# A transformer block with retention, differential attention and a convolved feed-forward layer

A Trainium2 kernel in Tile, and a series of changes to it. Each change is traced through the code, then its result is given.

The kernel normalises and modulates 1024 latent rows and 256 context rows, projects them, runs four retention heads and four differential-attention heads, and ends with a convolved feed-forward layer and a final norm. Large products run on TensorE as three passes over operands split into a high and a low F32R part; ScalarE and VectorE make most of the splits and move results out of PSUM, while Pool takes powers and some elementwise work. In the first block, `xs0` and `xs1` hold the eight row tiles, `square`, `power` and `scale` normalise them, and `latents` transposes them into `hT`, while `part_products` accumulates four output tiles in PSUM. Tile derives waits from the program order of reads and writes, and `in_order(begin)` adds order edges within PE, DVE, Activation and SP for that block.

## The inputs

The reference program's inputs, by name, type and shape:

~~~text
x: float32 [1, 1024, 1024]
c: float32 [1, 1024]
ctx: float32 [1, 256, 1024]
c_ctx: float32 [1024]
w_mod: float32 [1, 1024, 6144]
b_mod: float32 [1, 6144]
norm1_g: float32 [1, 1024]
w_in: float32 [1, 1024, 3584]
ret_decay_logit: float32 [1, 2, 4]
ret_gn_g: float32 [1, 2, 512]
diff_lambda: float32 [1, 4, 64]
diff_subln_g: float32 [1, 512]
w_out: float32 [1, 1024, 1024]
norm2_g: float32 [1, 1024]
w_up: float32 [1, 1024, 5632]
conv_w: float32 [1, 3, 5632]
conv_b: float32 [1, 5632]
w_down: float32 [1, 2816, 1024]
final_g: float32 [1024]
~~~

## The kernel

This version passes the check below. Parts that the changes do not touch are left out, as marked.

~~~python
import itertools
from contextlib import ExitStack, nullcontext
import concourse.bass as bass
import concourse.tile as tile
from concourse import mybir
from concourse._compat import with_exitstack
F32 = mybir.dt.float32
F32R = mybir.dt.float32r
BF16 = mybir.dt.bfloat16
AF = mybir.ActivationFunctionType
ALU = mybir.AluOpType
AX = mybir.AxisListType
PSUM = bass.MemoryType.PSUM
DRAM = bass.MemoryType.DRAM
P = 128
D = 1024
KD = D // P
L = 1024
NT = L // P
LC = 256
NTC = LC // P
LK = LC + L
NKT = LK // P
H = 4
DFF = 2816
NF = DFF // P
EPS = 1e-6
GN_EPS = 1e-5
LAMBDA_INIT = 0.2
RET_SCALE = 128.0 ** -0.5
DIFF_SCALE = 64.0 ** -0.5
COL_C = 0
COL_BMOD = 16
COL_N1 = 64
COL_N2 = 72
COL_SUB = 80
COL_CW = 84
COL_CB = COL_CW + 132
NCOLS = COL_CB + 44
SQP = float(P) ** 0.5
K_ID = 0
K_REL = K_ID + P
K_Q = K_REL + 2 * H * P
K_M = K_Q + 2 * H * P
K_K = K_M + 2 * P
NCONST = K_K + 2 * H
R_BMOD = 0
R_GN = 6144
R_FG = R_GN + 1024
R_DEC = R_FG + 1024
R_LAM = R_DEC + 8
TAIL = 3
EARLY = ("S1", "M1", "S0", "M0", "E1", "E0", "R", "C")
OPS = dict(S="scores", M="least", E="exp", R="ratio", C="combine", T="turn", K="turned", V="values", O="out", Q="square", f="rstd", n="norm", Y="final", h="high", l="low")
TAU = dict(S0=0.6383, M0=1.1607, E0=1.3358, S1=0.0000, M1=0.2496, E1=0.5394, R=1.5264, C=1.9075, T0=2.7282, K0=2.9894, T1=2.0034, K1=2.3845, T2=2.5020, K2=2.8031, V0=3.2166, V1=3.3979, V2=3.4379, O=3.5960, Q=3.7453, f=4.1465, n=4.3243, Y=4.9985, h=5.1177, l=5.1770)
FORCE = (mybir.EngineType.PE, mybir.EngineType.DVE, mybir.EngineType.Activation, mybir.EngineType.SP)
def r32(ap):
    return ap.bitcast(F32)
# ... lines 59 to 75 left out
):
    nc = tc.nc
    mm = nc.tensor.matmul
    kp = ctx.enter_context(tc.tile_pool(name="kp", bufs=1))
    edge = ctx.enter_context(tc.tile_pool(name="edge", bufs=1, side="right"))
    dr = ctx.enter_context(tc.tile_pool(name="dr", bufs=1, space=DRAM))
    cl = kp.tile([P, NCOLS], F32, name="cl")
    nc.sync.dma_start(out=cl, in_=cols)
    def pad(pool, n):
        nc.vector.memset(pool.tile([P, n // 4], F32, name="pad", bufs=1), 0.0)
    pad(kp, 96)
    pad(edge, 224)
    ident = kp.tile([P, P], F32, name="ident")
    nc.sync.dma_start(out=ident, in_=consts[:, K_ID : K_ID + P])
    mhalf = kp.tile([P, 32], F32, name="mhalf")
    nc.vector.memset(mhalf, -0.5)
    ones = kp.tile([P, P], F32, name="ones")
    nc.vector.memset(ones, 1.0)
    def rsqrt(out_ap, in_ap, mul, eps, n):
        nc.vector.tensor_scalar(out=out_ap, in0=in_ap, scalar1=mul, scalar2=eps, op0=ALU.mult, op1=ALU.add)
        nc.gpsimd.tensor_tensor(out=out_ap, in0=out_ap, in1=mhalf[:, :n], op=ALU.pow)
    def in_order(start):
        last = {}
        for ins in nc.cur_bb.bb.instructions[start:]:
            if ins.engine not in FORCE:
                continue
            if ins.engine in last:
                tc.add_manual_dep(ins, last[ins.engine].name, mybir.DependencyInfo(mybir.DependencyClass.NoSync, mybir.DependencyReason.DATA), reason="order")
            last[ins.engine] = ins
    def passes(ps, lt, rt, first, last, more=False):
        lh, ll = lt
        rh, rl = rt
        mm(ps, lh, rh, start=first, stop=False, skip_group_check=more)
        mm(ps, lh, rl, start=False, stop=False, skip_group_check=more)
        mm(ps, ll, rh, start=False, stop=last, skip_group_check=more)
    rqk_d = [dr.tile([P, 2, L], F32, name=f"rqk{h}") for h in range(H)]
    kvg_d = [dr.tile([P, H, 3, 2, P], F32, name=f"kvg{g}") for g in range(NKT // 2)]
    g1_d = dr.tile([P, D], F32, name="g1d")
    g2_d = dr.tile([P, D], F32, name="g2d")
    dq_d = [dr.tile([64, 2, 2, L], F32, name=f"dq{h}") for h in range(H)]
    dk_d = [dr.tile([64, 2, 2, LK], F32, name=f"dk{h}") for h in range(H)]
    dv_d = dr.tile([LK, 512], F32, name="dvd")
    x1_d = [dr.tile([P, D], F32, name=f"x1d{t}") for t in range(NT)]
    M = NF // 2
    a_d = [[dr.tile([P, 2, 512], F32, name=f"ad{i}_{m}") for m in range(M)] for i in range(3)]
    a_d.append([dr.tile([P, 2, 512], F32, name=f"ad3_{m}") for m in range((M + 1) // 2)])
    yr_d = [dr.tile([P, 2, H, 512], F32, name=f"yrd{i}") for i in range(2)]
    m2 = kp.tile([P, 2, KD], F32, name="m2")
    nlam = kp.tile([P, 1], F32, name="nlam")
    subg = kp.tile([P, H], F32, name="subg")
    aload = ctx.enter_context(ExitStack())
    with ExitStack() as p1:
        pctx = p1.enter_context(ExitStack())
        first = ExitStack()
        xr = first.enter_context(tc.tile_pool(name="xr", bufs=1, side="right"))
        hp = p1.enter_context(tc.tile_pool(name="hp", bufs=1))
        psx = p1.enter_context(ExitStack())
        pst = psx.enter_context(tc.tile_pool(name="pst1", bufs=3, space=PSUM, side="right"))
        psl = p1.enter_context(ExitStack())
        ps_a = psl.enter_context(tc.tile_pool(name="psa1", bufs=2, space=PSUM))
        psbS = psx.enter_context(ExitStack())
        ps_b = psbS.enter_context(tc.tile_pool(name="psb1", bufs=3, space=PSUM))
        banks = dict(mm=itertools.cycle([ps_b] * 3 + [ps_a] * 2))
        def mm_tile(name):
            return next(banks["mm"]).tile([P, 512], F32, name=name, tag="mm")
        def tr_tile(shape, name):
            return next(banks["tr"]).tile(shape, F32, name=name, tag="tr")
        ev = p1.enter_context(tc.tile_pool(name="ev", bufs=2))
        wp = p1.enter_context(tc.tile_pool(name="wp", bufs=5))
        hT = [[hp.tile([P, KD, 512], F32R, name=f"hT{a}{i}") for i in range(2)] for a in range(2)]
        xs0 = [xr.tile([P, D], F32, name=f"xs{t}") for t in range(4)]
        for t in range(4):
            nc.scalar.dma_start(out=xs0[t], in_=x[t * P : (t + 1) * P, :])
        cT = []
        sm = hp.tile([P, 16], F32, name="sm")
        mcol = hp.tile([P, KD, 2, 2], F32, name="mcol")
        csil = hp.tile([P, KD, 2], F32, name="csil")
        nc.scalar.activation(csil.rearrange("p k t -> p (k t)"), cl[:, COL_C : COL_C + 16], AF.Silu)
        def split_slice(src, pool):
            raw = wr.tile([P, 2, 512], F32, name="raw")
            nc.sync.dma_start(out=raw, in_=src)
            whi = pool.tile([P, 2, 512], F32R, name="whi")
            wlo = pool.tile([P, 2, 512], F32R, name="wlo")
# ... lines 159 to 161 left out
        def stream_parts(b):
            sl = []
            def more():
                kk = len(sl)
                sl.append(split_slice(w_in[b][:, 2 * kk : 2 * kk + 2, :], m2p if (b, kk) in ((5, 1), (2, 3)) else wp))
            def get(k, c0, c1):
                return tuple(t[:, k % 2, c0:c1] for t in sl[k // 2])
            return get, more
        def stream_block(b):
            get, more = stream_parts(b)
            for _ in range(KD // 2):
                more()
            return get
        rp = p1.enter_context(tc.tile_pool(name="rp", bufs=1))
        late = p1.enter_context(ExitStack())
        wr = late.enter_context(tc.tile_pool(name="wr", bufs=2))
        def lat_lhs(t, k):
            return tuple(hT[a][t // 4][:, k, (t % 4) * P : (t % 4 + 1) * P] for a in range(2))
        def ctx_lhs(t, k):
            return tuple(cT[a][:, k, t * P : (t + 1) * P] for a in range(2))
        def load_rope(kind):
            rtab = [rp.tile([P, 2, 512], F32, name=f"rtab{i}") for i in range(2)]
            for i in range(2):
                nc.sync.dma_start(out=rtab[i], in_=rope[:, kind, :, i * 512 : (i + 1) * 512])
            return rtab
        def load_kv(h, g, nm, s0):
            kv = rt.tile([P, 2, 2, P], F32, name=nm, bufs=3 + (s0 == 0))
            nc.sync.dma_start(out=kv, in_=kvg_d[g][:, h, s0 : s0 + 2])
            return kv
        def kvg_row(s):
            return lambda c: kvg_d[c // 2][:, :, s, c % 2, :]
        def dv_row(c):
            return dv_d[c * P : (c + 1) * P, :].rearrange("p (h e) -> p h e", h=H)
        class Pair:
            def __init__(self, n):
                self.h, self.g = divmod(n, NT // 2)
                self.qk = rt.tile([P, 2, 2, P], F32, name="qk")
                nc.sync.dma_start(out=self.qk, in_=rqk_d[self.h][:, :, 2 * self.g * P : (2 * self.g + 2) * P].rearrange("p i (s l) -> p i s l", s=2))
            def score(self):
# ... lines 201 to 203 left out
                self.qq = rt.tile(over, F32, name="qq")
                nc.gpsimd.tensor_tensor(out=self.qq, in0=self.qk[:, 0].unsqueeze(2).to_broadcast(over), in1=qd[:, self.h].unsqueeze(1).to_broadcast(over), op=ALU.mult)
                pc = tr_tile([P, 2, P], "pc2")
                for s in range(2):
                    mm(pc[:, s, :], self.qk[:, 1, s, :], self.qk[:, 0, s, :], start=True, stop=True)
                self.sc = rt.tile(over, F32, name="sc")
                nc.vector.tensor_tensor(out=self.sc, in0=pc.unsqueeze(2).to_broadcast(over), in1=dec[:, self.h].unsqueeze(1).to_broadcast(over), op=ALU.mult)
# ... lines 211 to 216 left out
            def squares(self):
                self.o = rt.tile([P, 2, 2, P], F32, name="o")
                nc.scalar.copy(self.o, self.po)
                jk = rt.tile([P, P], BF16, name="jk")
                self.ss = rt.tile([P, 4], F32, name="ss")
# ... lines 222 to 225 left out
            def gate(self):
# ... lines 227 to 229 left out
                self.y = rt.tile([P, 2, P], F32, name="y")
                nc.gpsimd.tensor_tensor(out=self.y, in0=self.o[:, :, 0, :], in1=self.o[:, :, 1, :], op=ALU.add)
                last_y[:] = [nc.gpsimd.tensor_tensor(out=self.y, in0=self.y, in1=self.sg, op=ALU.mult)]
            def turn(self):
# ... lines 234 to 236 left out
                yr = rt.tile([P, 2, 2, P], F32R, name="yr", bufs=1)
# ... lines 238 to 242 left out
        def states(heads):
# ... lines 244 to 248 left out
            def load_until(n):
                for i in range(len(kvs), min(n, len(seq))):
                    h, d, g, _ = seq[i]
                    kvs.append(kvs[-1] if g == 0 and d == 1 else load_kv(h, g, "kvs", 0))
            def scaled_keys(i):
                h, d = seq[i][:2]
                ks = rt.tile([P, 2, P], F32, name="ks")
                nc.scalar.activation(ks, kvs[i][:, 0], AF.Copy, scale=kd[:, h, d : d + 1])
                return ks
# ... lines 258 to 260 left out
            for i, (h, d, g, cs) in enumerate(seq):
                if i % len(one) == 0:
                    states_at[h] = [rt.tile([P, NT, P], F32, name=f"S{e}") for e in range(2)]
# ... lines 264 to 314 left out
        def tick():
            side["due"] += side["rate"]
            while side["due"] >= 1.0:
                side["due"] -= 1.0
                next(side["g"], None)
        def beside(g, rate, due=0.0):
            for _ in side["g"]:
                pass
            side.update(g=g, rate=rate, due=due)
        def natural(wget, lhs, tiles, finish):
            for t in tiles:
                pt = mm_tile("pn")
                for k in range(KD):
                    passes(pt, lhs(t, k), wget(k, 0, 512), k == 0, k == KD - 1)
                    tick()
                finish(t, pt)
        def store_to(dst, func=AF.Copy, scale=1.0, c0=0, center=False):
            def fin(t, pt):
                st = ev.tile([P, 4, P], F32, name="st")
                nc.scalar.activation(st.rearrange("p h e -> p (h e)"), pt, func, scale=scale)
                if center:
                    mu = ev.tile([P, 32], F32, name="mu")[:, 0:4]
                    nc.vector.tensor_reduce(out=mu, in_=st, axis=AX.X, op=ALU.add)
                    nc.vector.tensor_scalar(out=mu, in0=mu, scalar1=1.0 / P, scalar2=None, op0=ALU.mult)
                    nc.vector.tensor_tensor(out=st, in0=st, in1=mu.unsqueeze(2).to_broadcast([P, 4, P]), op=ALU.subtract)
                nc.sync.dma_start(out=dst(c0 + t), in_=st)
            return fin
        def split_store(src, dst):
            n = src.shape[-1]
            hl = ev.tile([P, 2, 512], F32R, name="xhl")
# ... lines 345 to 347 left out
        def rotated(pt, dst, rtab, blk, scale, col0, h, hf):
            xa = ev.tile([P, 512], F32, name="xa")
            xb = ev.tile([P, 512], F32, name="xb")
# ... lines 351 to 362 left out
        def natural_copy(xa, h, hf):
            pk = pst.tile([P, 4, P], F32, name="pk", tag="tr")
            for i in range(4):
                nc.tensor.transpose(pk[:, i, :], xa[:, i * P : (i + 1) * P], ident)
            st = ev.tile([P, 4, P], F32, name="st")
            nc.scalar.copy(st, pk)
            for i in range(2):
                nc.sync.dma_start(out=kvg_d[1 + 2 * hf + i][:, h, 0], in_=st[:, 2 * i : 2 * i + 2, :])
        def transposed(wget, dst, rtab, blk, scale, col0, order, nat=False):
            todo = None
            for h, hf in order:
# ... lines 374 to 383 left out
        def modulations2():
            def load(n):
                wt = m2p.tile([P, D], F32, name="wm2", bufs=4)
                tc.keep_in_program_order(nc.sync.dma_start(out=wt, in_=w_mod2[n // KD, n % KD]))
                return wt
            wts, acc, done = [], None, None
            for n in range(4 * KD + 3):
# ... lines 391 to 393 left out
                if k == 0 and n >= 3:
                    done, acc = acc, m2p.tile([P, D], F32, name="macc", bufs=2)
# ... lines 396 to 405 left out
        def turned_sums(i, acc):
            if i in (0, 3):
                dst = g1_d if i == 0 else g2_d
                for n in range(2):
                    pg = pst.tile([P, 512], F32, name="pg", tag="tr")
                    mm(pg, ones, acc[:, n * 512 : (n + 1) * 512], start=True, stop=True)
                    st = ev.tile([P, 512], F32, name="st")
                    nc.scalar.copy(st, pg)
                    nc.sync.dma_start(out=dst[:, n * 512 : (n + 1) * 512], in_=st)
            else:
                pg = pst.tile([P, KD, 2], F32, name="pg2", tag="tr")
# ... lines 417 to 425 left out
        with ExitStack() as p0:
            xp = p0.enter_context(tc.tile_pool(name="xp", bufs=1))
            cz = xp.tile([P, KD, 32], F32, name="cz")
            nc.gpsimd.memset(cz, 0.0)
            nc.vector.tensor_copy(cz[:, :, 0:2], csil)
            fold = xp.tile([P, 2], F32, name="fold")
# ... lines 432 to 434 left out
            bsc = xp.tile([P, KD], F32, name="bsc", bufs=7)
            nc.vector.tensor_scalar(out=bsc, in0=cl[:, COL_BMOD + 8 : COL_BMOD + 16], scalar1=1.0, scalar2=None, op0=ALU.add)
            def mod_load(d, q):
                wt = xp.tile([P, 4, 2 * P], F32, name="wt", bufs=5)
                nc.sync.dma_start(out=wt, in_=w_mod[d][:, 4 * q : 4 * q + 4, :])
                wts[d, q] = wt
            def mod_part(d, q):
                wt = wts.pop((d, q))
                for g in range(4):
                    mm(mods[32 * g : 32 * g + 32, d % 2], cz[:, 4 * q + g, :], wt[:, g, :], start=(q == 0), stop=(q == 1))
            def mod_row(d):
                rws[d] = xp.tile([P, 2 * P], F32, name="rw", bufs=2)
                nc.scalar.copy(rws[d], mods[:, d % 2])
            def mod_sums(d):
                rw = rws.pop(d)
                pm = pst.tile([P, 2, 2], F32, name="pm", tag="tr")
                for j in range(2):
                    mm(pm[:, j, :], rw[:, j * P : (j + 1) * P], fold, start=True, stop=True)
                nc.vector.tensor_scalar(out=mcol[:, d, 1, :], in0=pm[:, 1, :], scalar1=bsc[:, d : d + 1], scalar2=cl[:, COL_N1 + d : COL_N1 + d + 1], op0=ALU.add, op1=ALU.mult)
                nc.vector.tensor_scalar(out=mcol[:, d, 0, :], in0=pm[:, 0, :], scalar1=cl[:, COL_BMOD + d : COL_BMOD + d + 1], scalar2=None, op0=ALU.add)
            def square(xt, col):
                sq = xp.tile([P, D], BF16, name="sq", bufs=1)
                nc.scalar.activation(sq, xt, AF.Square, accum_out=sm[:, col : col + 1])
            def power(col):
                rsqrt(sm[:, col : col + 1], sm[:, col : col + 1], 1.0 / D, EPS, 1)
            def scale(xt, col, c0=0, c1=D):
                nc.vector.tensor_scalar(out=xt[:, c0:c1], in0=xt[:, c0:c1], scalar1=sm[:, col : col + 1], scalar2=None, op0=ALU.mult)
            def modulate(tiles, d, who, hi, lo):
                n = len(tiles) * P
                pt = pst.tile([P, 512], F32, name="pt", tag="tr")
                for i, t in enumerate(tiles):
                    nc.tensor.transpose(pt[:, i * P : (i + 1) * P], t[:, d * P : (d + 1) * P], ident)
                sh = mcol[:, d, 0, who : who + 1]
                a = mcol[:, d, 1, who : who + 1]
                nc.scalar.activation(hi, pt[:, :n], AF.Identity, scale=a, bias=sh)
                tmp = xp.tile([P, 512], F32, name="tmp", bufs=2)
                nc.vector.tensor_scalar(out=tmp[:, :n], in0=pt[:, :n], scalar1=a, scalar2=sh, op0=ALU.mult, op1=ALU.add)
                eng = nc.gpsimd if d % 2 else nc.vector
                eng.tensor_tensor(out=lo, in0=tmp[:, :n], in1=r32(hi), op=ALU.subtract)
            mods, wts, rws = mm_tile("pr").rearrange("p (a b) -> p a b", a=2), {}, {}
            part = [mm_tile("pn") for _ in range(4)]
            sl, raws, xc = [], [], []
            xs1 = [xp.tile([P, D], F32, name=f"xs1_{t}") for t in range(4)]
            def wget(k, c0, c1):
                return tuple(t[:, k % 2, c0:c1] for t in sl[k // 2])
            def w_load(kk, n=1):
                raws.append(wr.tile([P, 2, 512], F32, name="raw"))
                for i in range(0, 2, 2 // n):
                    nc.sync.dma_start(out=raws[-1][:, i : i + 2 // n], in_=w_in[6][:, 2 * kk + i : 2 * kk + i + 2 // n, :])
            def w_split(i0=0, i1=2):
                if i0 == 0:
                    sl.append(tuple(wp.tile([P, 2, 512], F32R, name=nm) for nm in ("whi", "wlo")))
                hi, lo = (t[:, i0:i1] for t in sl[-1])
                raw = raws[len(sl) - 1][:, i0:i1]
                nc.scalar.copy(hi, raw)
                nc.vector.tensor_tensor(out=lo, in0=raw, in1=r32(hi), op=ALU.subtract)
            def load_row(t):
                nc.sync.dma_start(out=xs1[t - 4], in_=x[t * P : (t + 1) * P, :])
            def latents(half, d):
                modulate((xs0, xs1)[half], d, 0, hT[0][half][:, d, :], hT[1][half][:, d, :])
            def context(d):
                modulate(xc, d, 1, cT[0][:, d, :], cT[1][:, d, :])
            def part_products(ts, k):
                if k > 0:
                    for t in ts:
                        passes(part[t], lat_lhs(t, k), wget(k, 0, 512), False, k == KD - 1)
                    return
                hi, lo = wget(k, 0, 512)
                for t in ts:
                    mm(part[t], lat_lhs(t, k)[0], hi, start=True, stop=False)
                    mm(part[t], lat_lhs(t, k)[0], lo, start=False, stop=False)
                for t in ts:
                    mm(part[t], lat_lhs(t, k)[1], hi, start=False, stop=False)
            def turn_over(n):
                for _ in range(n):
                    mm(part[3][:, :P], ones, ones, start=True, stop=True)
            store = store_to(dv_row, c0=NTC)
            begin = len(nc.cur_bb.bb.instructions)
            mod_load(0, 0)
            mod_load(0, 1)
            w_load(0, 2)
            for q in range(2):
                mod_load(1, q)
            mod_load(2, 0)
            turn_over(4)
            mod_part(0, 0)
            turn_over(4)
            square(xs0[0], 2)
            square(xs0[1], 3)
            power(2)
            power(3)
            scale(xs0[0], 2)
            square(xs0[2], 4)
            mod_part(0, 1)
            mod_load(2, 1)
            w_load(1)
            turn_over(2)
            mod_row(0)
            power(4)
            scale(xs0[1], 3)
            square(xs0[3], 5)
            mod_sums(0)
            turn_over(8)
            scale(xs0[2], 4)
            power(5)
            w_split(0, 1)
            scale(xs0[3], 5, 0, 2 * P)
            latents(0, 0)
            mod_part(1, 0)
            mod_part(1, 1)
            mod_row(1)
            mod_load(3, 0)
            mod_load(3, 1)
            scale(xs0[3], 5, 2 * P, D)
            w_split(1, 2)
            for k in range(KD):
                part_products((0, 1), k)
                if k == 0:
                    mod_sums(1)
                    latents(0, 1)
                if k < 2:
                    for q in range(2):
                        mod_part(k + 2, q)
                    mod_row(k + 2)
                if k == 5:
                    scale(xs1[2], 8)
                    scale(xs1[3], 9)
                if k >= 6:
                    latents(1, 4 * (k - 6))
                    latents(1, 4 * (k - 6) + 1)
                if 0 < k < 5:
                    load_row(k + 3)
# ... lines 567 to 573 left out
                if k + 2 < KD:
                    mod_sums(k + 2)
                    latents(0, k + 2)
                    if 0 < k < 5:
                        for q in range(2):
# ... lines 579 to 582 left out
                if k == 3:
                    square(xs1[0], 6)
                    square(xs1[1], 7)
                    power(6)
                    power(7)
                if k == 4:
                    scale(xs1[0], 6)
                    scale(xs1[1], 7)
                    square(xs1[2], 8)
                    square(xs1[3], 9)
                    power(8)
                    power(9)
                if k == 5:
                    first.close()
                    cp = pctx.enter_context(tc.tile_pool(name="cp", bufs=1, side="right"))
                    cT.extend(cp.tile([P, KD, LC], F32R, name=f"cT{a}") for a in range(2))
                    for t in range(NTC):
                        xc.append(xp.tile([P, D], F32, name="xc", tag="wt", bufs=5))
                        nc.sync.dma_start(out=xc[t], in_=ctxt[t * P : (t + 1) * P, :])
                if k >= 6:
                    latents(1, 4 * (k - 6) + 2)
                    latents(1, 4 * (k - 6) + 3)
            rtab = load_rope(1)
            for t in range(2):
                store(t, part[t])
            def between(t, k):
                if (t, k) == (4, 1):
                    for i in (2, 3):
                        store(i, part[i])
                if t == 4 and k in (3, 5):
                    i = (k - 3) // 2
                    square(xc[i], i)
                    power(i)
                if t == 4 and k in (5, 7):
                    i = (k - 5) // 2
                    scale(xc[i], i)
                if t == 5 and k % 2:
                    context(k - 1)
                    context(k)
            for t in (4, 5):
                pt = mm_tile("pn")
                for k in range(KD):
                    passes(pt, lat_lhs(t, k), wget(k, 0, 512), k == 0, k == KD - 1)
                    between(t, k)
                store(t, pt)
            in_order(begin)
        rc = late.enter_context(tc.tile_pool(name="rc", bufs=1))
        gn = rc.tile([P, 2, 512], F32, name="gn")
        lg = rc.tile([P, 8], F32, name="lg")
        dec = rc.tile([P, H, 2, P], F32, name="dec")
        qd = rc.tile([P, H, 2, P], F32, name="qd")
        kd = rc.tile([P, H, 2], F32, name="kd")
        cd = rc.tile([P, 8], F32, name="cd")
        geps = rc.tile([P, 1], F32, name="geps")
        nc.vector.memset(geps, GN_EPS * P)
        m2p = m2c.enter_context(tc.tile_pool(name="m2p", bufs=1))
        pad(m2p, 128)
        natural(wget, lat_lhs, range(6, NT), store)
        natural(wget, ctx_lhs, range(NTC), store_to(dv_row))
        wg = stream_block(5)
        beside(modulations2(), 37 / 156)
        transposed(wg, dk_d, rtab, 32, 1.0, LC, by_head[:1])
        for h in range(H):
            pt = mm_tile("pc")
            for k in range(KD):
                passes(pt[:, :LC], wg(k, h * P, (h + 1) * P), tuple(cT[a][:, k, :] for a in range(2)), k == 0, k == KD - 1)
            split_store(pt[:, :LC], dk_d[h][:, :, :, 0:LC])
        transposed(wg, dk_d, rtab, 32, 1.0, LC, by_head[1:])
        with tc.tile_pool(name="rc0", bufs=1) as r0:
            lp = r0.tile([P, 4, 64], F32, name="lp")
            nc.sync.dma_start(out=lp.rearrange("p a b -> p (a b)"), in_=rows[0, R_LAM : R_LAM + 256].partition_broadcast(P))
            nc.sync.dma_start(out=lg, in_=rows[0, R_DEC : R_DEC + 8].partition_broadcast(P))
            mk = r0.tile([P, 2, P], F32, name="mk")
            for dst, c0, n in ((dec, K_REL, H * 2 * P), (qd, K_Q, H * 2 * P), (mk, K_M, 2 * P)):
                nc.sync.dma_start(out=dst, in_=consts[:, c0 : c0 + n].rearrange("p (h d l) -> p h d l", d=2, l=P) if dst is not mk else consts[:, c0 : c0 + n].rearrange("p (d l) -> p d l", d=2))
            nc.sync.dma_start(out=kd, in_=consts[:, K_K : K_K + 2 * H].rearrange("p (h d) -> p h d", d=2))
            nc.sync.dma_start(out=gn, in_=rows[0, R_GN : R_GN + 1024].rearrange("(d e) -> d e", d=2).partition_broadcast(P))
            lpm = r0.tile([P, 2, 64], F32, name="lpm")
            nc.vector.tensor_tensor(out=lpm, in0=lp[:, 0:4:2, :], in1=lp[:, 1:4:2, :], op=ALU.mult)
            ls = r0.tile([P, 2], F32, name="ls")
# ... lines 663 to 666 left out
            ez = r0.tile([P, 8], F32, name="ez")
            zz = r0.tile([P, 8], F32, name="zz")
            z2 = r0.tile([P, 8], F32, name="z2")
            acc = r0.tile([P, 8], F32, name="acc")
# ... lines 671 to 693 left out
        wg = stream_block(2)
        natural(wg, ctx_lhs, range(NTC), store_to(kvg_row(1), center=True))
        natural(wg, lat_lhs, range(NT), store_to(kvg_row(1), c0=NTC, center=True))
        wg = stream_block(1)
        natural(wg, ctx_lhs, range(NTC), store_to(kvg_row(0), scale=RET_SCALE))
# ... lines 699 to 703 left out
        rt = rtx.enter_context(tc.tile_pool(name="rt", bufs=2, side="right"))
# ... lines 705 to 708 left out
        tr2 = psb2.enter_context(tc.tile_pool(name="tr2", bufs=2, space=PSUM))
        mm2 = psb2.enter_context(tc.tile_pool(name="mm2", bufs=1, space=PSUM))
# ... lines 711 to 724 left out
        alv, alp, alk, al, alpad, alq = [aload.enter_context(tc.tile_pool(name=f"al{nm}", bufs=2, side="right", reuse_waits="tile")) for nm in ("v", "p", "k", "", "pad", "q")]
        pss = {m: aload.enter_context(tc.tile_pool(name=f"pss{m}", bufs=1, space=PSUM, side="right", reuse_waits="tile")) for m in (1, 0)}
        alpad.tile([P, 1024], F32, name="alpad", bufs=1)
        n_units = NT * H
        units = {}
        class Unit:
            def __init__(self, i):
                self.h, self.qt = divmod(i, NT)
                self.gain = subg[:, self.h : self.h + 1]
                self.mt = al.tile([P, 2], F32, name="mt", bufs=3)
                self.s = al.tile([P, 2], F32, name="sa", bufs=5)
                self.pa, self.p, self.pt, self.aT = {}, {}, {}, None
            def scores(self, m):
                self.pa[m] = pss[m].tile([P, 1536], F32, name="pA")
# ... lines 739 to 742 left out
            def least(self, m):
                nc.vector.tensor_reduce(out=self.mt[:, m : m + 1], in_=self.pa[m][:, :LK], axis=AX.X, op=ALU.min)
            def exp(self, m):
                self.p[m] = alp.tile([P, LK], F32, name=f"p{m}")
                nc.scalar.activation(self.p[m], self.pa[m][:, :LK], AF.Exp, scale=-1.0, bias=self.mt[:, m : m + 1], accum_out=self.s[:, m : m + 1])
            def ratio(self):
                self.r = al.tile([P, 32], F32, name="r")[:, 0:1]
                nc.vector.reciprocal(self.r, self.s[:, 1:2])
                nc.vector.scalar_tensor_tensor(out=self.r, in0=self.r, scalar=self.s[:, 0:1], in1=nlam, op0=ALU.mult, op1=ALU.mult)
            def combine(self):
                nc.vector.scalar_tensor_tensor(out=self.p[0], in0=self.p[1], scalar=self.r, in1=self.p[0], op0=ALU.mult, op1=ALU.add)
            def turn(self, g):
                self.pt[g] = psa.tile([P, 4, P], F32, name="pt", tag="s", bufs=2)
                for i in range(min(4, NKT - 4 * g)):
                    nc.tensor.transpose(self.pt[g][:, i, :], self.p[0][:, (4 * g + i) * P : (4 * g + i + 1) * P], ident)
            def turned(self, g):
                if self.aT is None:
                    self.aT = at.tile([P, NKT, P], F32, name="aT")
                n = min(4, NKT - 4 * g)
                nc.scalar.copy(self.aT[:, 4 * g : 4 * g + n, :], self.pt[g][:, :n, :])
            def values(self, g):
                if g == 0:
                    self.pv = psa.tile([P, P], F32, name="pv", tag="s", bufs=2)
                for c in range(4 * g, min(4 * g + 4, NKT)):
                    mm(self.pv, self.aT[:, c, :], self.v[:, c, :], start=(c == 0), stop=(c == NKT - 1))
            def out(self):
                self.o = at.tile([P, P], F32, name="oa")
                nc.scalar.copy(self.o, self.pv)
            def square(self):
                self.ss = at.tile([P, 1], F32, name="ssa")
                jk = at.tile([P, P], BF16, name="jka")
                nc.scalar.activation(jk, self.o, AF.Square, accum_out=self.ss)
                self.e = at.tile([P, 1], F32, name="e")
                nc.gpsimd.tensor_tensor(out=self.e, in0=self.s[:, 0:1], in1=self.s[:, 0:1], op=ALU.mult)
            def rstd(self):
                nc.vector.scalar_tensor_tensor(out=self.ss, in0=self.e, scalar=EPS * P, in1=self.ss, op0=ALU.mult, op1=ALU.add)
                self.pool_ins = nc.gpsimd.tensor_tensor(out=self.ss, in0=self.ss, in1=mhalf[:, :1], op=ALU.pow)
            def norm(self):
                nc.scalar.activation(self.o, self.o, AF.Copy, scale=self.ss)
            def final(self):
                self.hi, self.lo = (yT[a][self.qt // 4][:, H + self.h, self.qt % 4 * P : (self.qt % 4 + 1) * P] for a in range(2))
                self.py = psa.tile([P, P], F32, name="pty", tag="s", bufs=2)
                nc.tensor.transpose(self.py, self.o, ident)
            def high(self):
                nc.scalar.activation(self.hi, self.py, AF.Copy, scale=self.gain)
            def low(self):
                nc.vector.scalar_tensor_tensor(out=self.lo, in0=self.py, scalar=self.gain, in1=r32(self.hi), op0=ALU.mult, op1=ALU.subtract)
            def run(self, op):
                f, *g = op
                getattr(self, OPS[f])(*(int(x) for x in g))
        cur = {}
        def load(i):
            h, qt = divmod(i, NT)
            eng, ms = nc.gpsimd, ((1, 2), (0, 1)) if i == 0 else ((0, 2),)
            if qt % 4 == 0:
                cur["q"] = alq.tile([P, 2, 2, 4 * P], F32R, name="qhl")
            if qt == 0:
                cur["k"] = alk.tile([P, 2, LK], F32R, name="ks")
# ... lines 801 to 807 left out
            if qt == 0:
                cur["v"] = alv.tile([P, NKT, P], F32, name="va")
                last_va[:] = [eng.dma_start(out=cur["v"], in_=dv_d[:, h * P : (h + 1) * P].rearrange("(c p) e -> p c e", p=P))]
            return dict(cur)
        warm = al.tile([P, 64], F32, name="warm", bufs=1)
# ... lines 813 to 825 left out
    ypa = ctx_ya.enter_context(tc.tile_pool(name="ypa", bufs=1))
    ctx_y = ctx.enter_context(ExitStack())
    ypb = ctx_y.enter_context(tc.tile_pool(name="ypb", bufs=1))
    yT = [[p.tile([P, KD, 512], F32R, name=f"yT{a}{i}") for i, p in enumerate((ypa, ypb))] for a in range(2)]
    ctx_wo = ctx.enter_context(ExitStack())
    wo = ctx_wo.enter_context(tc.tile_pool(name="wo", bufs=1))
    g1 = wo.tile([P, D], F32, name="g1")
    def out_weights(n, sl, eng=nc.sync, low=nc.vector, lag=0):
        raws = []
        for k in range(KD + lag):
            if k < KD:
                raw = wo.tile([P, 512], F32, name="woraw", bufs=4)
# ... lines 838 to 840 left out
            if k >= lag:
                whi = wo.tile([P, 512], F32R, name="wohi", bufs=9)
                wlo = wo.tile([P, 512], F32R, name="wolo", bufs=9)
# ... lines 844 to 848 left out
    with ExitStack() as p2:
        at = p2.enter_context(tc.tile_pool(name="at", bufs=2))
        psa = p2.enter_context(tc.tile_pool(name="psa", bufs=1, space=PSUM))
# ... lines 852 to 877 left out
    wst = ctx_r.enter_context(tc.tile_pool(name="wst", bufs=2, side="right"))
    wop = ctx_r.enter_context(tc.tile_pool(name="wop", bufs=6, side="right"))
    psA = ctx_r.enter_context(tc.tile_pool(name="psA", bufs=4, space=PSUM))
    def split_op(src):
        hi = wop.tile([P, 4, P], F32R, name="whi")
        lo = wop.tile([P, 4, P], F32R, name="wlo")
        nc.scalar.copy(hi, src)
        nc.vector.tensor_tensor(out=lo, in0=src, in1=r32(hi), op=ALU.subtract)
        return hi, lo
    def raw_load(name, src, pool=None):
        o = (pool or wst).tile([P, KD, P], F32, name=name)
        nc.sync.dma_start(out=o, in_=src)
        return o
    def product(ps, op, tt, first):
        hi, lo = op
        for k in range(4):
            passes(ps, (hi[:, k, :], lo[:, k, :]), (tt[0][:, k, :], tt[1][:, k, :]), first and k == 0, k == 3, not first)
            tick()
    B11, B21, B22, T1 = [tuple(yT[a][i][:, c : c + 4, :] for a in range(2)) for i, c in ((0, 0), (0, 4), (1, 0), (1, 4))]
    rawp = ExitStack()
    x1hp = rawp.enter_context(tc.tile_pool(name="x1h", bufs=1, side="right"))
    rwp = rawp.enter_context(tc.tile_pool(name="rwp", bufs=1, side="right"))
    pstS = ExitStack()
    pst = pstS.enter_context(tc.tile_pool(name="pst3", bufs=2, space=PSUM, side="right"))
    x1lS = ExitStack()
    x1lp = x1lS.enter_context(tc.tile_pool(name="x1l", bufs=1, side="right"))
    xo = x1lS.enter_context(tc.tile_pool(name="xo", bufs=1, side="right"))
    x1 = [(x1lp if t < 4 else x1hp).tile([P, D], F32, name=f"x1_{t}") for t in range(NT)]
    raw0 = rwp.tile([P, KD, 512], F32, name="raw0")
    sm2 = rwp.tile([P, 64], F32, name="sm2")
    for t in range(NT):
        nc.sync.dma_start(out=x1[t], in_=x[t * P : (t + 1) * P, :])
    def norm2(t):
        nc.sync.dma_start(out=x1_d[t], in_=x1[t])
        sq = xo.tile([P, D], BF16, name="sq2")
        nc.scalar.activation(sq, x1[t], AF.Square, accum_out=sm2[:, t : t + 1])
        rsqrt(sm2[:, t : t + 1], sm2[:, t : t + 1], 1.0 / D, EPS, 1)
        nc.vector.tensor_scalar(out=x1[t], in0=x1[t], scalar1=sm2[:, t : t + 1], scalar2=None, op0=ALU.mult)
    def turned(hf, d, raw, on_act):
        pt = pst.tile([P, 512], F32, name="pt3", tag="tr")
# ... lines 918 to 923 left out
    def split_to(src, tt, c):
        nc.scalar.copy(tt[0][:, c, :], src)
        nc.vector.tensor_tensor(out=tt[1][:, c, :], in0=src, in1=r32(tt[0][:, c, :]), op=ALU.subtract)
    def turned0():
        for d in range(KD):
            turned(0, d, raw0[:, d, :], d % 2 == 0)
            split_to(raw0[:, d, :], (B11, B21)[d // 4], d % 4)
            yield
    NPRE = 3
    NSUM = 2
# ... lines 934 to 941 left out
    def sums_in_place(a, b):
        a1, a2, b1, b2 = a[:, 0:4, :], a[:, 4:8, :], b[:, 0:4, :], b[:, 4:8, :]
        nc.gpsimd.tensor_tensor(out=b1, in0=b1, in1=b2, op=ALU.add)
        nc.gpsimd.tensor_tensor(out=a1, in0=b1, in1=a1, op=ALU.subtract)
        nc.gpsimd.tensor_tensor(out=a2, in0=a2, in1=a1, op=ALU.subtract)
    with ExitStack() as p3:
        ps = p3.enter_context(tc.tile_pool(name="ps3", bufs=2, space=PSUM))
        for n in range(2):
# ... lines 950 to 952 left out
            for t in range(NT):
                pt = ps.tile([P, 512], F32, name="po3", tag="mm")
# ... lines 955 to 958 left out
                gated = wo.tile([P, 512], F32, name="gated")
# ... lines 960 to 975 left out
    tpp = ctx_t.enter_context(tc.tile_pool(name="tpp", bufs=1, reuse_waits="tile"))
    cmb = ctx_t.enter_context(tc.tile_pool(name="cmb", bufs=1, reuse_waits="tile"))
    psB = ctx_r.enter_context(tc.tile_pool(name="psB", bufs=2, space=PSUM))
    T2, T3, T4 = [tuple(tpp.tile([P, 4, 512], F32R, name=f"T{i}{a}") for a in range(2)) for i in (2, 3, 4)]
    tmpS = ExitStack()
    tmpT = tmpS.enter_context(tc.tile_pool(name="tmpT", bufs=1, side="right"))
    def turned1():
        def less(o, a, b):
            nc.vector.tensor_tensor(out=o, in0=a, in1=b, op=ALU.subtract)
        for c in range(4):
            r12 = tmpT.tile([P, 512], F32, name="r12", bufs=2)
# ... lines 987 to 990 left out
            r22 = tmpT.tile([P, 512], F32, name="r22")
# ... lines 992 to 1004 left out
    def bank(name, pool=None):
        return (next(bank_cycle) if pool is None else pool).tile([P, 512], F32, name=name, tag="bank")
    def first_sum(chain, second):
        ua = cmb.tile([P, L], F32, name="ua", bufs=2)
        nc.scalar.copy(ua[:, :512], chain)
        nc.vector.tensor_tensor(out=ua[:, :512], in0=second, in1=ua[:, :512], op=ALU.add)
        return ua
    def combined(j):
        a, b = raws.pop(0)
        a1, a2, b1, b2 = a[:, 0:4, :], a[:, 4:8, :], b[:, 0:4, :], b[:, 4:8, :]
        if j < NSUM:
            s3 = cmb.tile([P, 4, P], F32, name="cmb", bufs=3)
            nc.gpsimd.tensor_tensor(out=s3, in0=b2, in1=a1, op=ALU.subtract)
            return dict(p3=a2, p4=b2, p5=b1, p6=a1, p7=s3)
        s1, s2, s3 = [cmb.tile([P, 4, P], F32, name="cmb", bufs=3) for _ in range(3)]
# ... lines 1020 to 1037 left out
    psC = ctx_r.enter_context(tc.tile_pool(name="psC", bufs=2, space=PSUM, side="right"))
# ... lines 1039 to 1048 left out
    with ExitStack() as p4:
        up = p4.enter_context(tc.tile_pool(name="up", bufs=2, side="right", reuse_waits="tile"))
        def conv(u, idx):
            w = [cl[:, COL_CW + i * 44 + idx : COL_CW + i * 44 + idx + 1] for i in range(3)]
            t = up.tile([P, L], F32, name="tconv", bufs=4)
# ... lines 1054 to 1057 left out
        third_b = p4.enter_context(tc.tile_pool(name="third_b", bufs=1, side="right", reuse_waits="tile"))
        raws.append(up_load(NSUM))
        held = {}
        def down_operands(j, g):
# ... lines 1062 to 1065 left out
            if not odd:
                s34 = up.tile([P, 2, 512], F32, name="s34", bufs=1)
# ... lines 1068 to 1071 left out
            s21 = up.tile([P, 2, 512], F32, name="s21", bufs=1)
# ... lines 1073 to 1077 left out
        class Block:
            def __init__(self, j):
                self.j = j
                self.ops = ops[j] if j < NSUM else combined(j)
            def op(self, p):
                return split_op(self.ops[p])
            def begin(self):
# ... lines 1085 to 1092 left out
                self.ub = up.tile([P, L], F32, name="ub")
# ... lines 1094 to 1130 left out
        C = 512
        def flat(t):
            return t.rearrange("p a b -> p (a b)")
        def split1(src):
            hi, lo = split_op(src.rearrange("p (a b) -> p a b", b=P))
            return flat(hi), flat(lo)
        def step(pd, a, b, first, last, more=False, ts=range(4)):
            for t in ts:
                passes(pd[t], tuple(g[:, t * P : (t + 1) * P] for g in a), b, first, last, more)
        c1 = [bank(f"c1_{t}", psB if t < 2 else psC) for t in range(4)]
        c2 = [bank(f"c2_{t}", psA) for t in range(4)]
        for m in range(2):
            pa = flat(raw_load("wra", a_d[0][m].rearrange("p c (a b) -> p (c a) b", b=P)))
            pb = wst.tile([P, KD, P], F32, name="wrb")
# ... lines 1145 to 1153 left out
    with ExitStack() as p5:
        dop = p5.enter_context(tc.tile_pool(name="dop", bufs=2, side="right", reuse_waits="tile"))
        fin = p5.enter_context(tc.tile_pool(name="fin", bufs=1, side="right", reuse_waits="tile"))
        wres = p5.enter_context(tc.tile_pool(name="wres", bufs=1, reuse_waits="tile"))
        slots = itertools.cycle(("wra", "wrb"))
        def a_pair(i, m, n=2, alone=False):
            raw = raw_load(next(slots), a_d[i][m].rearrange("p c (a b) -> p (c a) b", b=P)) if n == 2 else wst.tile([P, KD, P], F32, name=next(slots))
# ... lines 1161 to 1165 left out
            o = dop.tile([P, 2, 2 * C], F32R, name="ghl")
# ... lines 1167 to 1169 left out
        def less(o, a, b):
            nc.vector.tensor_tensor(out=o, in0=a, in1=b, op=ALU.subtract)
        def resident(dtype):
            return wres.tile([P, C], dtype, name="W", bufs=4 * M)
        def first_difference(m):
            less(W[m, 0, 0], W[m, 0, 1], W[m, 0, 0])
        W = {}
# ... lines 1177 to 1189 left out
        acc = [fin.tile([P, D], F32, name=f"acc{t}") for t in range(NT)]
        g2bc = fin.tile([P, D], F32, name="g2bc")
        nc.sync.dma_start(out=g2bc, in_=g2_d)
        fg = fin.tile([P, D], F32, name="fg")
        nc.sync.dma_start(out=fg, in_=rows[0, R_FG : R_FG + D].partition_broadcast(P))
        sm4 = fin.tile([P, NT, 2], F32, name="sm4")
        halves = [slice(0, C), slice(C, D)]
        def keep(pd, r, c):
            for t in range(4):
                nc.scalar.copy(acc[4 * r + t][:, halves[c]], pd[t])
        def add_to(pd, r, c):
            for t in range(4):
                dst = acc[4 * r + t][:, halves[c]]
                nc.vector.tensor_tensor(out=dst, in0=pd[t], in1=dst, op=ALU.add)
        def residual(t, c, src=None):
            xt = fin.tile([P, C], F32, name="x1t", bufs=4)
# ... lines 1206 to 1209 left out
            jk = fin.tile([P, C], BF16, name="jk", bufs=2)
            nc.scalar.activation(jk, dst, AF.Square, accum_out=sm4[:, t, c : c + 1])
        def rstd(t):
            nc.vector.tensor_tensor(out=sm4[:, t, 0:1], in0=sm4[:, t, 0:1], in1=sm4[:, t, 1:2], op=ALU.add)
            rsqrt(sm4[:, t, 0:1], sm4[:, t, 0:1], 1.0 / D, EPS, 1)
        def scaled(t, c0, c1_):
            x_ = acc[t][:, c0:c1_]
            nc.vector.scalar_tensor_tensor(out=x_, in0=x_, scalar=sm4[:, t, 0:1], in1=fg[:, c0:c1_], op0=ALU.mult, op1=ALU.mult)
            nc.sync.dma_start(out=out[t * P : (t + 1) * P, c0:c1_], in_=x_)
# ... lines 1219 to 1270 left out
def shape_constants():
# ... lines 1272 to 1277 left out
    k[:, K_REL:K_Q] = np.tile(np.concatenate([np.maximum(rel, 0), np.maximum(-rel, 0)], axis=1), H)
    k[:, K_Q:K_M] = np.tile(np.concatenate([i + 1, P - i])[None, :], H)
    k[:, K_M:K_K] = np.concatenate([rel >= 0, rel <= 0], axis=1)
    k[:, K_K:] = np.tile(np.stack([P - 1 - i, i], axis=1), H)
# ... lines 1282 to 1296 left out
    def col(v):
        return v.reshape(-1, P).T
# ... lines 1299 to 1306 left out
    def kmajor(w, nb):
        k, n = w.shape
        return w.reshape(k // P, P, nb, n // nb).transpose(2, 1, 0, 3)
# ... lines 1310 to 1327 left out
def kernel(**inputs):
# ... lines 1329 to 1332 left out
    args = [nc.dram_tensor(n, v.shape, mybir.dt.from_np(v.dtype), kind="ExternalInput").ap() for n, v in arrays.items()]
    out = nc.dram_tensor("out_0_dram", (L, D), F32, kind="ExternalOutput").ap()
# ... lines 1335 to 1339 left out
~~~

## The check

Each version is built for the chip and then run in the instruction-level simulator with its race detector on. The run must end, and the outputs must be finite and agree with the reference within bounds. A version can fail by a data race (a PSUM bank conflict among them), a semaphore race, a deadlock, NaN or inf, wrong values, a read of memory that it has not written, or a refusal by the build. The simulator fills memory that was never written with NaN and refuses most reads of bytes that still belong to an earlier tile. Tile gives a tile its slot at its first write; tiles of one tag take their slots in the order in which the code first writes them, while other ready work may be reordered; a deadlock over slots is found when the kernel is built.

## Change 1, to the kernel above

~~~diff
--- before.py
+++ after.py
@@ -518,7 +518,7 @@
             mod_load(2, 0)
             turn_over(4)
             mod_part(0, 0)
-            turn_over(4)
+            turn_over(10)
             square(xs0[0], 2)
             square(xs0[1], 3)
             power(2)
@@ -534,7 +534,7 @@
             scale(xs0[1], 3)
             square(xs0[3], 5)
             mod_sums(0)
-            turn_over(8)
+            turn_over(4)
             scale(xs0[2], 4)
             power(5)
             w_split(0, 1)
@@ -562,8 +562,8 @@
                 if k >= 6:
                     latents(1, 4 * (k - 6))
                     latents(1, 4 * (k - 6) + 1)
-                if 0 < k < 5:
-                    load_row(k + 3)
+                if 1 < k < 6:
+                    load_row(k + 2)
                 n = k + 4
                 if n < KD:
                     for q in range(2):
@@ -602,7 +602,6 @@
                 if k >= 6:
                     latents(1, 4 * (k - 6) + 2)
                     latents(1, 4 * (k - 6) + 3)
-            rtab = load_rope(1)
             for t in range(2):
                 store(t, part[t])
             def between(t, k):
@@ -637,6 +636,7 @@
         nc.vector.memset(geps, GN_EPS * P)
         m2p = m2c.enter_context(tc.tile_pool(name="m2p", bufs=1))
         pad(m2p, 128)
+        rtab = load_rope(1)
         natural(wget, lat_lhs, range(6, NT), store)
         natural(wget, ctx_lhs, range(NTC), store_to(dv_row))
         wg = stream_block(5)
~~~

The change alters two `turn_over` counts, issues the `load_row` calls one step of `k` later, and moves `load_rope(1)` past `in_order(begin)`. Two things are to be checked: whether `rtab` is loaded before `transposed` reads it, and whether each `xs1` tile is loaded before the `square` and `scale` that read it.

`load_rope(1)` now stands after `pad(m2p, 128)`. It binds `rtab` to two `rp` tiles of [P, 2, 512] and fills each with `nc.sync.dma_start`. The reader `transposed(wg, dk_d, rtab, 32, 1.0, LC, by_head[:1])` comes below it, after two `natural` calls and `stream_block(5)`. Binding and load both precede the read, and Tile turns that order into a wait, so this place holds.

Under `if 1 < k < 6:` the call `load_row(k + 2)` fills `xs1[0]`, `xs1[1]`, `xs1[2]`, `xs1[3]` at k = 2, 3, 4, 5. The squares of `xs1[0]` and `xs1[1]` sit in the later `if k == 3:` block, and that of `xs1[2]` sits in `if k == 4:` below `load_row(6)`; all three follow their loads. `square(xs1[3], 9)` sits in the same `if k == 4:` block, one trip before `load_row(7)`. No earlier write exists for Tile to wait on, so ScalarE reads unwritten bytes.

A second fault follows at k = 5: `scale(xs1[3], 9)` stands above `load_row(7)`, so the row would land unscaled. The k = 4 read is met first.

Verdict: it reads memory that it has not written, or goes out of bounds.

Result: the version read memory that it had not written, or went out of bounds.

~~~text
RuntimeError: Attempt to read data for sbuf tensor xs1_3_210 (id: 32) accessed memory that's uninitialized
~~~

## Change 2, to the kernel above

~~~diff
--- before.py
+++ after.py
@@ -144,8 +144,6 @@
         wp = p1.enter_context(tc.tile_pool(name="wp", bufs=5))
         hT = [[hp.tile([P, KD, 512], F32R, name=f"hT{a}{i}") for i in range(2)] for a in range(2)]
         xs0 = [xr.tile([P, D], F32, name=f"xs{t}") for t in range(4)]
-        for t in range(4):
-            nc.scalar.dma_start(out=xs0[t], in_=x[t * P : (t + 1) * P, :])
         cT = []
         sm = hp.tile([P, 16], F32, name="sm")
         mcol = hp.tile([P, KD, 2, 2], F32, name="mcol")
@@ -489,36 +487,31 @@
                 nc.scalar.copy(hi, raw)
                 nc.vector.tensor_tensor(out=lo, in0=raw, in1=r32(hi), op=ALU.subtract)
             def load_row(t):
-                nc.sync.dma_start(out=xs1[t - 4], in_=x[t * P : (t + 1) * P, :])
+                nc.sync.dma_start(out=xs0[t] if t < 4 else xs1[t - 4], in_=x[t * P : (t + 1) * P, :])
             def latents(half, d):
                 modulate((xs0, xs1)[half], d, 0, hT[0][half][:, d, :], hT[1][half][:, d, :])
             def context(d):
                 modulate(xc, d, 1, cT[0][:, d, :], cT[1][:, d, :])
             def part_products(ts, k):
-                if k > 0:
-                    for t in ts:
-                        passes(part[t], lat_lhs(t, k), wget(k, 0, 512), False, k == KD - 1)
-                    return
-                hi, lo = wget(k, 0, 512)
                 for t in ts:
-                    mm(part[t], lat_lhs(t, k)[0], hi, start=True, stop=False)
-                    mm(part[t], lat_lhs(t, k)[0], lo, start=False, stop=False)
-                for t in ts:
-                    mm(part[t], lat_lhs(t, k)[1], hi, start=False, stop=False)
+                    passes(part[t], lat_lhs(t, k), wget(k, 0, 512), k == 0, k == KD - 1)
             def turn_over(n):
                 for _ in range(n):
                     mm(part[3][:, :P], ones, ones, start=True, stop=True)
             store = store_to(dv_row, c0=NTC)
             begin = len(nc.cur_bb.bb.instructions)
             mod_load(0, 0)
+            for t in range(3):
+                load_row(t)
             mod_load(0, 1)
+            load_row(3)
             w_load(0, 2)
             for q in range(2):
                 mod_load(1, q)
             mod_load(2, 0)
             turn_over(4)
             mod_part(0, 0)
-            turn_over(4)
+            turn_over(10)
             square(xs0[0], 2)
             square(xs0[1], 3)
             power(2)
@@ -534,7 +527,7 @@
             scale(xs0[1], 3)
             square(xs0[3], 5)
             mod_sums(0)
-            turn_over(8)
+            turn_over(4)
             scale(xs0[2], 4)
             power(5)
             w_split(0, 1)
@@ -556,14 +549,11 @@
                     for q in range(2):
                         mod_part(k + 2, q)
                     mod_row(k + 2)
-                if k == 5:
-                    scale(xs1[2], 8)
-                    scale(xs1[3], 9)
-                if k >= 6:
-                    latents(1, 4 * (k - 6))
-                    latents(1, 4 * (k - 6) + 1)
-                if 0 < k < 5:
-                    load_row(k + 3)
+                if k == 7:
+                    latents(1, 2)
+                    latents(1, 3)
+                if 1 < k < 6:
+                    load_row(k + 2)
                 n = k + 4
                 if n < KD:
                     for q in range(2):
@@ -582,16 +572,11 @@
                     w_split()
                 if k == 3:
                     square(xs1[0], 6)
+                    power(6)
+                if k == 4:
                     square(xs1[1], 7)
-                    power(6)
+                    scale(xs1[0], 6)
                     power(7)
-                if k == 4:
-                    scale(xs1[0], 6)
-                    scale(xs1[1], 7)
-                    square(xs1[2], 8)
-                    square(xs1[3], 9)
-                    power(8)
-                    power(9)
                 if k == 5:
                     first.close()
                     cp = pctx.enter_context(tc.tile_pool(name="cp", bufs=1, side="right"))
@@ -599,13 +584,22 @@
                     for t in range(NTC):
                         xc.append(xp.tile([P, D], F32, name="xc", tag="wt", bufs=5))
                         nc.sync.dma_start(out=xc[t], in_=ctxt[t * P : (t + 1) * P, :])
+                    square(xs1[2], 8)
+                    scale(xs1[1], 7)
+                    power(8)
+                    square(xs1[3], 9)
+                    scale(xs1[2], 8)
+                    power(9)
+                    scale(xs1[3], 9)
                 if k >= 6:
-                    latents(1, 4 * (k - 6) + 2)
-                    latents(1, 4 * (k - 6) + 3)
-            rtab = load_rope(1)
+                    latents(1, 4 * (k - 6))
+                    latents(1, 4 * (k - 6) + 1)
             for t in range(2):
                 store(t, part[t])
             def between(t, k):
+                if (t, k) == (4, 0):
+                    latents(1, 6)
+                    latents(1, 7)
                 if (t, k) == (4, 1):
                     for i in (2, 3):
                         store(i, part[i])
@@ -637,6 +631,7 @@
         nc.vector.memset(geps, GN_EPS * P)
         m2p = m2c.enter_context(tc.tile_pool(name="m2p", bufs=1))
         pad(m2p, 128)
+        rtab = load_rope(1)
         natural(wget, lat_lhs, range(6, NT), store)
         natural(wget, ctx_lhs, range(NTC), store_to(dv_row))
         wg = stream_block(5)
~~~

The change loads `xs0` through `load_row`, simplifies `part_products`, and reschedules `turn_over`, the `xs1` work, `latents` and `load_rope(1)`. Two things are to be checked: whether each `xs0` and `xs1` tile is loaded before its `square` and `scale`, and whether `latents(1, 6)` and `latents(1, 7)` write `hT` before the products of tile 4 read those slices.

`load_row` now picks `xs0[t] if t < 4 else xs1[t - 4]`. Row tiles 0, 1, 2 are loaded after `mod_load(0, 0)` and row tile 3 after `mod_load(0, 1)`, all above `square(xs0[0], 2)`. For `xs1`, `load_row(k + 2)` runs at k = 2, 3, 4, 5. `square(xs1[0], 6)` is at k = 3, `square(xs1[1], 7)` at k = 4, and the squares of `xs1[2]` and `xs1[3]` are at k = 5 below `load_row(7)`. Each column goes `square`, `power`, `scale` in that order. Every read has its write above it, and Tile waits on that.

`latents(1, d)` covers d = 0, 1 at k = 6, d = 2 to 5 at k = 7, and d = 6, 7 in `between(4, 0)`, after `mod_sums(6)` and `mod_sums(7)` at k = 4, 5. Tile 4's products read slice k at step k, so slices 6 and 7 are written before step 1 and read at steps 6 and 7. The transposes go to `pst` banks, leaving `pt` accumulating.

`passes` with `k == 0` opens each `part` tile with `start=True` and adds the same three products, and `rtab` is bound above `transposed`.

Verdict: it passes the check.

Result: the version passed the check.

## Change 3, to the kernel above

This one passes the check and is taken as given; later changes start from it.

~~~diff
--- before.py
+++ after.py
@@ -518,7 +518,7 @@
             mod_load(2, 0)
             turn_over(4)
             mod_part(0, 0)
-            turn_over(4)
+            turn_over(10)
             square(xs0[0], 2)
             square(xs0[1], 3)
             power(2)
@@ -534,7 +534,7 @@
             scale(xs0[1], 3)
             square(xs0[3], 5)
             mod_sums(0)
-            turn_over(8)
+            turn_over(4)
             scale(xs0[2], 4)
             power(5)
             w_split(0, 1)
~~~

## Change 4, on top of change 3

~~~diff
--- before.py
+++ after.py
@@ -602,7 +602,6 @@
                 if k >= 6:
                     latents(1, 4 * (k - 6) + 2)
                     latents(1, 4 * (k - 6) + 3)
-            rtab = load_rope(1)
             for t in range(2):
                 store(t, part[t])
             def between(t, k):
@@ -637,6 +636,7 @@
         nc.vector.memset(geps, GN_EPS * P)
         m2p = m2c.enter_context(tc.tile_pool(name="m2p", bufs=1))
         pad(m2p, 128)
+        rtab = load_rope(1)
         natural(wget, lat_lhs, range(6, NT), store)
         natural(wget, ctx_lhs, range(NTC), store_to(dv_row))
         wg = stream_block(5)
~~~

The change moves `rtab = load_rope(1)` from before the first `store` calls to after `pad(m2p, 128)`, outside the instructions that `in_order(begin)` chains. Two things are to be checked: whether the `rtab` tiles of `rp` share no bytes with live tiles of `rc` or `m2p`, and whether `rtab` is bound and loaded before its first reader, `transposed`.

`rp` is entered on `p1` before `late` and its pools, and it stays open until `p1` ends. `rc` on `late` and `m2p` on `m2c` are opened while `rp` is still open, so their slots lie outside its own. `load_rope` asks `rp` for `rtab0` and `rtab1`, each 2 × 512 × 4 = 4096 bytes per partition with `bufs=1`. These are the same two tiles of the same pool as in the version it starts from; only the moment of the request moves. Neither `geps`, `dec` and the other `rc` tiles nor the `m2p` pad share their bytes.

Between the old and the new position stand the `store` calls, `between`, the products of tiles 4 and 5 and the `rc` declarations, and none is handed `rtab`. The name is bound after `pad(m2p, 128)`, and `transposed(wg, dk_d, rtab, 32, 1.0, LC, by_head[:1])` comes after `natural` and `stream_block(5)`. Both DMAs read the input `rope` and write the tiles above that call. The loads carry no edge from `in_order(begin)`, but Tile's read-after-write wait orders them before the reader.

Verdict: it passes the check.

Result: the version passed the check.
